# A change to a kernel

A Trainium2 kernel in raw Bass. Each change is traced through the code before it is run; then its result is given, and at the end why.

## The inputs

From the reference program:

~~~python
D_MODEL = 1024
BATCH = 1
SEQ = 256
DEPTH = 2
DEC_BATCH = 8
DEC_SEQ = 4
PAST_LEN = 2048
PAGE_SIZE = 128
N_EVEN = (DEPTH + 1) // 2
N_ODD = DEPTH // 2
RET_HEADS = 4
RET_DK = 128
RET_DV = 128
RET_WIDTH = RET_HEADS * RET_DK
RET_CHUNK = 128
ROPE_BASE = 10000.0
CONV_DIM = D_MODEL // 2
CONV_WIDTH = 3
AB_IN = 4 * RET_WIDTH + 3 * CONV_DIM
AB_OUT = RET_HEADS * RET_DV + CONV_DIM
HG_HEADS = 8
HG_DK = D_MODEL // HG_HEADS
HG_DV = D_MODEL // HG_HEADS
HG_DIM = HG_HEADS * HG_DK
HG_CHUNK = 64
PEER_HEADS = 8
PEER_DK = 256
N_KEYS = 128
N_EXPERTS = N_KEYS * N_KEYS
PEER_TOPK = 16
PEER_BLOCK = 128
NORM_EPS = 1e-6
kernel_name = 'retconv_hgrn2_peer_adaln_step'
_drawn_inputs = setup_inputs
def setup_inputs(seed: int = 0) -> dict:
    key = jax.random.key(seed)
    ks = jax.random.split(key, 24)
    D = D_MODEL
    def nrm(k, shape, s):
        return jax.random.normal(k, shape, jnp.float32) * s
    return {
        'x_prompt': nrm(ks[0], (BATCH, SEQ, D), 1.0),
        'x_sample': nrm(ks[1], (DEC_BATCH, DEC_SEQ, D), 1.0),
        'state_ret': nrm(ks[2], (N_EVEN, DEC_BATCH, RET_HEADS, RET_DK, RET_DV), 0.5),
        'state_conv': nrm(ks[3], (N_EVEN, DEC_BATCH, CONV_WIDTH - 1, CONV_DIM), 1.0),
        'state_hgrn': nrm(ks[4], (N_ODD, DEC_BATCH, HG_HEADS, HG_DK, HG_DV), 0.5),
        'c_prompt': nrm(ks[5], (BATCH, D), 1.0),
        'c_sample': nrm(ks[6], (DEC_BATCH, D), 1.0),
        'ada_w': nrm(ks[7], (DEPTH, D, 6 * D), 0.5 * D ** -0.5),
        'ada_b': nrm(ks[8], (DEPTH, 6 * D), 0.02),
        'norm_mix_g': 1.0 + nrm(ks[9], (DEPTH, D), 0.02),
        'norm_ffn_g': 1.0 + nrm(ks[10], (DEPTH, D), 0.02),
        'ab_w_in': nrm(ks[11], (N_EVEN, D, AB_IN), D ** -0.5),
        'ret_norm_g': 1.0 + nrm(ks[12], (N_EVEN, RET_HEADS, RET_DV), 0.02),
        'conv_w': nrm(ks[13], (N_EVEN, CONV_WIDTH, CONV_DIM), CONV_WIDTH ** -0.5),
        'ab_w_out': nrm(ks[14], (N_EVEN, AB_OUT, D), AB_OUT ** -0.5),
        'hg_w_in': nrm(ks[15], (N_ODD, D, 4 * HG_DIM), D ** -0.5),
        'hg_lower_bounds': nrm(ks[16], (DEPTH, HG_DIM), 0.1),
        'hg_norm_g': 1.0 + nrm(ks[17], (N_ODD, HG_HEADS, HG_DV), 0.02),
        'hg_w_out': nrm(ks[18], (N_ODD, HG_DIM, D), HG_DIM ** -0.5),
        'peer_wq': nrm(ks[19], (DEPTH, D, PEER_HEADS * PEER_DK), D ** -0.5),
        'peer_keys': nrm(ks[20], (DEPTH, PEER_HEADS, 2, N_KEYS, PEER_DK // 2), (PEER_DK // 2) ** -0.5),
        'peer_u': nrm(ks[21], (DEPTH, N_EXPERTS, D), D ** -0.5),
        'peer_v': nrm(ks[22], (DEPTH, N_EXPERTS, D), 0.5),
        'final_norm_g': 1.0 + nrm(ks[23], (D,), 0.02),
    }
def setup_inputs(seed=0):
    import zlib
    import numpy as np
    out = dict(_drawn_inputs(seed))
    spreads = {}
    factors = {'norm_ffn_g': 3.199, 'ret_norm_g': 7.177, 'hg_norm_g': 8.0, 'final_norm_g': 2.904}
    for name, (base, spread) in spreads.items():
        noise = np.random.default_rng([zlib.crc32(name.encode()), seed]).standard_normal(out[name].shape)
        drawn = base * np.exp(spread * noise) if base else spread * noise
        out[name] = __import__('jax').numpy.asarray(drawn.astype(out[name].dtype))
    for name, factor in factors.items():
        out[name] = (out[name] * factor).astype(out[name].dtype)
    return out
~~~

## The kernel

This version passes the check below. Parts that the changes do not touch are left out, as marked.

~~~python
from contextlib import ExitStack
import numpy as np
import concourse.bass as bass
from concourse import mybir
F32 = mybir.dt.float32
F32R = mybir.dt.float32r
U32 = mybir.dt.uint32
ALU = mybir.AluOpType
ACT = mybir.ActivationFunctionType
AX = mybir.AxisListType
P = 128
D_MODEL = 1024
KC = D_MODEL // P
T_PROMPT = 256
N_SEQ, L_SEQ = 8, 4
T_SAMPLE = N_SEQ * L_SEQ
T = T_PROMPT + T_SAMPLE
PAST_LEN = 2048
LAYERS = 2
RET_HEADS = 4
HG_HEADS = 8
# ... lines 22 to 24 left out
LISTS = 2 * PEER_HEADS
EPS = 1e-6
LOWEST = -3.0e38
NS = N_SEQ + 2
TILES = [(0, P), (P, P), (T_PROMPT, T_SAMPLE)]
# ... lines 30 to 35 stand in the diff
ROWS = 512
SECTIONS = [("ada0a", 16), ("ab_in", AB_IN), ("ada0b", 32), ("ab_out", OUT), ("wq0", WQ), ("u0", EXP), ("ada1", ADA),
            ("v0", EXP), ("hg_in", HG_IN), ("hg_out", OUT), ("wq1", WQ), ("u1", EXP), ("v1", EXP)]
COUNT = dict(SECTIONS)
FIRST, SPLIT, LINEAR = {}, {}, {}
# ... lines 41 to 46 left out
FOLLOWED = {"ab_out": "wq0", "wq0": "u0", "v0": "hg_in", "hg_in": "hg_out", "hg_out": "wq1", "wq1": "u1", "u1": "v1"}
TOKENS = 24
LOG_GAMMA = np.log(1.0 - 2.0 ** (-5.0 - np.arange(RET_HEADS)))
# ... lines 50 to 65 left out
def trunk(nc, t):
    with ExitStack() as ctx:
# ... lines 68 to 72 left out
        hs = sb("hs", [P, 2, KC, T], F32R)
        raw = sb("raw", [P, RING, D_MODEL])
        spl = sb("spl", [P, 2, 2, D_MODEL], F32R)
        mod = sb("mod", [P, ADA, NS])
# ... lines 77 to 82 left out
        rstd = sb("rstd", [P, T])
# ... lines 84 to 93 left out
        ret_gain = small[:, 32:36]
        hg_gain = small[:, 36:44]
# ... lines 96 to 115 left out
        proj0 = r0.take(AB_IN, T)
# ... lines 117 to 124 left out
        roped = r0.take(2 * RET_HEADS, T)
# ... lines 126 to 139 left out
        proj1 = r1.take(HG_IN, T)
# ... lines 141 to 180 left out
        amp = sb("amp", [P, KC, NS])
# ... lines 182 to 185 left out
        lin_free = sem("lin_free")
# ... lines 187 to 192 left out
        sq_ready, var_ready, std_ready = sem("sq_ready"), sem("var_ready"), sem("std_ready")
        h_ready, h_high, h_low = sem("h_ready"), sem("h_high"), sem("h_low")
# ... lines 195 to 198 left out
        sqo_ready, varo_ready, stdo_ready = sem("sqo_ready"), sem("varo_ready"), sem("stdo_ready")
# ... lines 200 to 218 left out
        def section(eng, name, step, first=False, groups=None):
# ... lines 220 to 233 left out
        def of_head(head, times, more):
            pair, j = head
            return pair * (2 * times) + (j * times + more)
        def after(name, i, s, ahead=1):
# ... lines 238 to 242 left out
        def _(sp):
            def load(name, src, before=None, groups_before=0):
                def step(i, s):
# ... lines 246 to 254 left out
                    sp.dma_start(raw[:, s, :], src[i * 4 + s]).then_inc(raw_landed[s], 16)
# ... lines 256 to 270 left out
        def _(pool):
            for dst, src in ((ident[:], t["ident"]), (ones[:], t["ones"]), (iota[:], t["iota"]),
                             (ada_b[:], t["ada_b"]), (norm_g[:], t["norm_g"]), (small[:, 32:64], t["gains"]),
                             (cs[:], t["c"])):
                pool.dma_start(dst, src).then_inc(const_landed, 16)
            pool.dma_start(x, t["x"]).then_inc(x_landed, 16)
            for dst, src in ((cos_t, t["cos"]), (sin_t, t["sin"]), (swap, t["swap"]), (q_decay, t["q_decay"]),
# ... lines 278 to 280 left out
                pool.dma_start(dst, src).then_inc(ret_tables, 16)
            def peer(l):
# ... lines 283 to 288 left out
                with pool.Fori(0, T // TOKENS) as i:
                    for g in range(TOKENS // 4):
                        n = i * (TOKENS // 4) + (T // 4 * l + g)
                        pool.wait_ge(second_ready, n + 1)
                        pool.tensor_tensor(apart[:, g % 2], iota[:, None, :].broadcast_to([P, 4, P]),
                                           choice[:, 1, bass.ds(i * TOKENS + 4 * g, 4)][:, :, None].broadcast_to([P, 4, P]),
                                           ALU.subtract).then_inc(apart_ready, 1)
                pool.wait_ge(half_done, 2 * (SPLIT[f"v{l}"] + KC + 1))
# ... lines 297 to 304 left out
            for dst, src in ((restart, t["restart"]), (lev_mask, t["lev_mask"]), (lev_masks[0:T_SAMPLE], t["lev_masks"]),
                             (h_seq_mask[0:T_SAMPLE], t["seq_mask"]), (bounds, t["bounds"])):
                pool.dma_start(dst, src).then_inc(hg_tables, 16)
# ... lines 308 to 314 left out
            with pool.Fori(0, HG_HEADS // 2 - 1) as pair:
                for j in range(2):
                    store_state((pair, j), j)
                    pool.wait_ge(s_stored[j], pair * 16 + 16)
# ... lines 319 to 321 left out
            for j in range(2):
                pool.wait_ge(s_stored[j], 16 * (HG_HEADS // 2))
# ... lines 324 to 332 left out
        def _(act):
            def high_half(number, group, slot, part):
                act.wait_ge(raw_landed[slot], (group + 1) * 16)
                if not (isinstance(number, int) and number < 2):
                    act.wait_ge(half_done, number * 2 + (part - 3))
                cols = slice(HALF * part, HALF * part + HALF)
                act.activation(spl[:, slot % 2, 0, cols], raw[:, slot, cols], ACT.Copy).then_inc(high_ready, 1)
# ... lines 340 to 346 left out
            def read_out(name, reader, groups, first=False):
# ... lines 348 to 355 left out
                section(act, name, step, first=first, groups=groups)
            def cond_row(g):
                act.wait_ge(ada_full, 4 * g + 4)
                act.activation(cond_rows[g % 2], ps[0:NS, 6 + g % 2, :], ACT.Copy).then_inc(ada_row, 2)
            def cond_column(g):
                act.wait_ge(ada_turned, 2 * g + 2)
                for q in range(4):
                    c = 4 * g + q
                    ins = act.activation(mod[:, c, :], ps[:, g % 2, NS * q:NS * q + NS], ACT.Identity, bias=ada_b[:, 0, c:c + 1])
                ins.then_inc(ada_read, 2)
            def conditioning(groups):
                for g in groups:
                    cond_row(g)
                    if g > groups[0]:
                        cond_column(g - 1)
                cond_column(groups[-1])
            def next_row(g, r):
                act.wait_ge(ada_full, g * 4 + 4)
                act.activation(half_rows, ps[0:NS, 0, 256 * r:256 * r + 256], ACT.Copy).then_inc(ada_row, 1)
            def next_column(g, r, chunk):
                act.wait_ge(ada_turned, g * 2 + (r + 1))
                for q in range(2):
                    c = chunk + (2 * r + q)
                    ins = act.activation(mod[:, bass.ds(c, 1), :].rearrange("p a n -> p (a n)"), ps[:, 1, NS * q:NS * q + NS],
                                         ACT.Identity, bias=ada_b[:, 1, bass.ds(c, 1)])
                ins.then_inc(ada_read, 1)
            def copy_out(name, dst, func, groups, first=False):
                def reader(i, s):
                    act.activation(dst[:, bass.ds(i * 4 + s, 1), :], ps[:, s % 2:s % 2 + 1, 0:T], func).then_inc(lin_free, 1)
                read_out(name, reader, groups, first)
            def only_split(name):
                section(act, name, lambda i, s: split_high(name, i, s))
            def norm(j):
                if j == 0:
# ... lines 390 to 401 stand in the diff
                act.wait_ge(state_stored, 64 if l == 0 else 80)
                copy_out(f"wq{l}", query, ACT.Copy, (0, WQ // 4))
                act.wait_ge(x_spilled, 16 * (l + 1))
                def expert_in(i, s):
                    act.activation(gates[:, bass.ds(i * 4 + s, 1), :], ps[:, s % 2:s % 2 + 1, 0:T], ACT.Gelu).then_inc(gelu_ready, 1)
                read_out(f"u{l}", expert_in, groups=(0, topk_row // 4))
                act.wait_ge(topk_done, l + 1)
                act.activation(rstd[:], rstd[:], ACT.Exp).then_inc(exped, 1)
                read_out(f"u{l}", expert_in, groups=(topk_row // 4, EXP // 4))
                if l == 0:
                    act.sem_inc(second_ready, 2)
                with act.Fori(0, T // TOKENS) as i:
                    for g in range(TOKENS // 4):
                        n = i * (TOKENS // 4) + (T // 4 * l + g)
                        act.wait_ge(apart_ready, n + 1)
                        act.activation(apart[:, g % 2], apart[:, g % 2].bitcast(F32), ACT.Square).then_inc(apart_squared, 1)
# ... lines 418 to 427 left out
                def weight_high(e, slot):
                    act.activation(hs[:, 0, bass.ds(slot, 1), :], gates[:, bass.ds(e, 1), :], ACT.Copy).then_inc(w_high, 1)
# ... lines 430 to 449 left out
            act.activation(swapped[:, 0:RET_HEADS, :], h[:, 0:RET_HEADS, :], ACT.Square).then_inc(sqo_ready, 1)
            for hd in range(RET_HEADS):
                act.wait_ge(varo_ready, hd + 1)
                act.activation(roped[:, hd, :], roped[:, hd, :], ACT.Sqrt).then_inc(stdo_ready, 1)
# ... lines 454 to 465 left out
            act.activation(logf, proj1[:, 8:16, :], ACT.Ln).then_inc(log_ready, 1)
            act.wait_ge(gates_ready, 1)
            def stage_head(head, slot):
                for k in range(3):
                    act.activation(stage[:, slot, k:k + 1, :], proj1[:, bass.ds(of_head(head, 1, 8 * k), 1), :], ACT.Copy).then_inc(staged, 1)
# ... lines 471 to 474 left out
            def tokens_out(head):
                for k, dst in enumerate((h_vtok, h_ktok)):
                    act.wait_ge(tok_full, of_head(head, 2, k + 1))
                    act.activation(dst[:, 0:2, :], ps[:, 6 + k, 0:2 * P].rearrange("p (c v) -> p c v", v=P), ACT.Copy)
                    act.activation(dst[0:32, 2, :], ps[0:32, 6 + k, 2 * P:3 * P], ACT.Copy).then_inc(tok_out, 1)
            def output_out(head):
                act.wait_ge(o_full, of_head(head, 1, 1))
                act.activation(h[:, bass.ds(of_head(head, 1, 0), 1), :], ps[:, 0:1, 0:T], ACT.Copy).then_inc(o_out, 1)
# ... lines 483 to 497 left out
            act.wait_ge(o_out, HG_HEADS)
            act.wait_ge(sqo_ready, 3)
            act.activation(logf, h, ACT.Square).then_inc(sqo_ready, 1)
            for hd in range(HG_HEADS):
                act.wait_ge(varo_ready, RET_HEADS + hd + 1)
                act.activation(proj1[:, 8 + hd, :], proj1[:, 8 + hd, :], ACT.Sqrt).then_inc(stdo_ready, 1)
            high_input(5)
            only_split("hg_out")
            peer(1)
            norm(4)
        @block.vector
        def _(dve):
            chained, taken = Tally(), Tally()
            def link(ins):
                chained.count()
                ins.then_inc(chain, 1)
                dve.wait_ge(chain, chained.at())
# ... lines 515 to 521 left out
            def low(number, slot):
                for part in range(2):
                    dve.wait_ge(high_ready, number * 2 + (part + 1))
                    cols = slice(HALF * part, HALF * part + HALF)
                    dve.tensor_tensor(spl[:, slot % 2, 1, cols], raw[:, slot, cols],
                                      spl[:, slot % 2, 0, cols].bitcast(F32), ALU.subtract).then_inc(low_ready, 1)
# ... lines 528 to 530 left out
            def only_split(name, first=False, groups=None):
                section(dve, name, lambda i, s: split_low(name, i, s), first=first, groups=groups)
            def mean_root(j):
                s = product()
                dve.tensor_scalar(rstd[:], s[:, 0:T], 1.0 / D_MODEL, None, ALU.mult).then_inc(glue_free, 1)
                released()
# ... lines 537 to 563 stand in the diff
                if k_static:
                    gp, gsq = gate[:, k, 0:1], gate[:, k, 1:9]
                else:
                    gp = mod[:, bass.ds(k + gate, 1), 0:1].rearrange("p a t -> p (a t)")
                    gsq = mod[:, bass.ds(k + gate, 1), 1:9].rearrange("p a t -> p (a t)")
                dve.scalar_tensor_tensor(out=xk[:, 0:T_PROMPT], in0=bank[:, 0:T_PROMPT], scalar=gp,
                                         in1=xk[:, 0:T_PROMPT], op0=ALU.mult, op1=ALU.add)
                dve.tensor_tensor(samp_tmp, bank[:, T_PROMPT:T].rearrange("p (s j) -> p s j", j=L_SEQ),
                                  gsq[:, :, None].broadcast_to([P, N_SEQ, L_SEQ]), ALU.mult).then_inc(freed, 1)
                dve.wait_ge(freed, freed_value)
                xs = xk[:, T_PROMPT:T].rearrange("p (s j) -> p s j", j=L_SEQ)
                return dve.tensor_tensor(xs, xs, samp_tmp, ALU.add)
            def project_out(name, gate):
                def step(i, s):
                    split_low(name, i, s)
                    dve.wait_ge(half_done, i * 8 + 2 * (SPLIT[name] + s + 1))
                    ins = add_to_x(i * 4 + s, False, ps[:, s % 2, :], gate, lin_free, i * 4 + (LINEAR[name] + s + 1))
# ... lines 581 to 584 left out
                dve.sem_inc(x_ready, 1)
            def retention():
                dve.wait_ge(ret_tables, 16 * 10)
                dve.wait_ge(lin_free, LINEAR["ab_out"])
                for c in range(2 * RET_HEADS):
                    s = product()
                    dve.tensor_tensor(swapped[:, c, :], s[:, 0:T], sin_t, ALU.mult).then_inc(glue_free, 1)
                link(dve.tensor_tensor(roped, proj0[:, 0:8, :], cos_t[:, None, :].broadcast_to([P, 8, T]), ALU.mult))
                released()
                dve.tensor_tensor(roped, roped, swapped, ALU.add).then_inc(roped_ready, 1)
                dve.wait_ge(roped_ready, 1)
                dve.tensor_tensor(qd, roped[:, 0:4, :], q_decay, ALU.mult).then_inc(qd_ready, 1)
# ... lines 597 to 600 left out
                dve.tensor_tensor(ret_vmask[:, :, :], vtok[0:32, 2, 0:1, :].broadcast_to([T_SAMPLE, N_SEQ, P]),
                                  seq_mask[0:32, :, None].broadcast_to([T_SAMPLE, N_SEQ, P]), ALU.mult).then_inc(vmask_ready, 1)
                for c, (_, n) in enumerate(TILES):
                    s = product()
                    dve.tensor_tensor(ktok[0:n, c, :, :], s[0:n, :].rearrange("p (h v) -> p h v", v=P),
                                      key_decay[0:n, c, :, None].broadcast_to([n, RET_HEADS, P]), ALU.mult).then_inc(glue_free, 1)
# ... lines 607 to 615 left out
                for hd in range(RET_HEADS):
                    ins = dve.scalar_tensor_tensor(out=ret_s2[:, hd, :], in0=ret_s1[:, hd, :], scalar=float(np.exp(LOG_GAMMA[hd] * P)),
                                                   in1=s[:, hd * P:(hd + 1) * P], op0=ALU.mult, op1=ALU.add)
                ins.then_inc(glue_free, 1)
                for hd in range(RET_HEADS):
                    s = product()
                    dve.tensor_copy(h[:, hd, :], s[:, 0:T]).then_inc(glue_free, 1)
                for hd in range(RET_HEADS):
                    for half_seq in range(2):
                        s = product()
                        st = ret_state[:, 4 * half_seq:4 * half_seq + 4, hd, :]
                        dve.scalar_tensor_tensor(out=st, in0=st, scalar=float(np.exp(LOG_GAMMA[hd] * L_SEQ)),
                                                 in1=s.rearrange("p (q v) -> p q v", v=P), op0=ALU.mult, op1=ALU.add).then_inc(glue_free, 1)
                    if hd + 1 < RET_HEADS:
                        dve.tensor_tensor(ret_vmask[:, :, :], vtok[0:32, 2, hd + 1:hd + 2, :].broadcast_to([T_SAMPLE, N_SEQ, P]),
                                          seq_mask[0:32, :, None].broadcast_to([T_SAMPLE, N_SEQ, P]), ALU.mult).then_inc(vmask_ready, 1)
                released()
                dve.memset(conv_z[:, :, 0:2], 0.0)
                dve.tensor_tensor(conv_z[:, :, 2:], proj0[:, 20:24, 0:T_PROMPT], proj0[:, 24:28, 0:T_PROMPT], ALU.mult)
                for c in range(4):
                    cg = proj0[:, 20 + c, T_PROMPT:T].rearrange("p (s j) -> p s j", j=L_SEQ)
                    xin = proj0[:, 24 + c, T_PROMPT:T].rearrange("p (s j) -> p s j", j=L_SEQ)
                    ins = dve.tensor_tensor(conv_zs[:, c, :, 2:6], cg, xin, ALU.mult)
                link(ins)
                dve.tensor_copy(conv_tail, conv_z[:, :, T_PROMPT:T_PROMPT + 2])
                dve.tensor_copy(conv_tails, conv_zs[:, :, :, 4:6]).then_inc(state_ready, 1)
                def dst(c):
                    return h[:, 4 + c, 0:T_PROMPT], h[:, 4 + c, T_PROMPT:T].rearrange("p (s j) -> p s j", j=L_SEQ)
                for c in range(4):
                    a, b = dst(c)
                    dve.tensor_scalar(a, conv_z[:, c, 0:T_PROMPT], conv_w[:, 0, c:c + 1], None, ALU.mult)
                    ins = dve.tensor_scalar(b, conv_zs[:, c, :, 0:4], conv_w[:, 0, c:c + 1], None, ALU.mult)
                link(ins)
                for w in (1, 2):
                    for c in range(4):
                        a, b = dst(c)
                        dve.scalar_tensor_tensor(out=a, in0=conv_z[:, c, w:w + T_PROMPT], scalar=conv_w[:, w, c:c + 1],
                                                 in1=a, op0=ALU.mult, op1=ALU.add)
                        ins = dve.scalar_tensor_tensor(out=b, in0=conv_zs[:, c, :, w:w + 4], scalar=conv_w[:, w, c:c + 1],
# ... lines 655 to 661 stand in the diff
                for hd in range(heads):
                    s = product()
# ... lines 664 to 676 stand in the diff
                link(dve.tensor_tensor(lbt, bounds[:, 0, :], bounds[:, 1, :], ALU.max))
                dve.tensor_tensor(bounds, bounds, lbt[:, None, :].broadcast_to([P, 2, HG_HEADS]), ALU.subtract).then_inc(bound_in, 1)
                dve.wait_ge(bound_out, 1)
                link(dve.tensor_tensor(lbt, bounds[:, 0, :], bounds[:, 1, :], ALU.add))
                link(dve.reciprocal(lbt, lbt))
                link(dve.tensor_tensor(lb, bounds[:, 1, :], lbt, ALU.mult))
                link(dve.tensor_scalar(one_lb, lb, -1.0, 1.0, ALU.mult, ALU.add))
                for hd in range(HG_HEADS):
                    f = proj1[:, 8 + hd, :]
                    ins = dve.tensor_scalar(f, f, one_lb[:, hd:hd + 1], lb[:, hd:hd + 1], ALU.mult, ALU.add)
                ins.then_inc(keep_ready, 1)
                dve.wait_ge(log_ready, 1)
                dve.tensor_scalar(proj1[:, 8:16, :], proj1[:, 8:16, :], -1.0, 1.0, ALU.mult, ALU.add).then_inc(gates_ready, 1)
                def halves(v, m):
                    n = T_PROMPT if m > 2 else T
                    w = v[:, 0:n].rearrange("p (n m) -> p n m", m=2 * m)
                    return w[:, :, 0:m], w[:, :, m:2 * m], w[:, :, m - 1:m].broadcast_to([P, n // (2 * m), m])
                def distances(head, slot):
                    b = fac[:, slot, 8, :]
                    link(dve.tensor_tensor_scan(b, restart, logf[:, bass.ds(of_head(head, 1, 0), 1), :].rearrange("p a t -> p (a t)"), 0.0, ALU.mult, ALU.add))
                    for lev, m in enumerate(LEVELS):
                        b1, b2, mid = halves(b, m)
                        d1, d2, _ = halves(fac[:, slot, lev, :], m)
                        dve.tensor_tensor(d1, mid, b1, ALU.subtract)
                        dve.tensor_tensor(d2, b2, mid, ALU.subtract)
                    for lo, hi, m in ((0, T_PROMPT, P), (T_PROMPT, T, L_SEQ)):
                        bb = b[:, lo:hi].rearrange("p (n m) -> p n m", m=m)
                        dd = fac[:, slot, 7, lo:hi].rearrange("p (n m) -> p n m", m=m)
                        ins = dve.tensor_tensor(dd, bb[:, :, m - 1:m].broadcast_to([P, (hi - lo) // m, m]), bb, ALU.subtract)
# ... lines 706 to 717 left out
                def scores(head, slot):
                    dve.wait_ge(tok_out, of_head(head, 2, 1))
                    dve.tensor_tensor(h_vmask[0:32], h_vtok[0:32, 2:3, :].broadcast_to([T_SAMPLE, N_SEQ, P]),
                                      h_seq_mask[0:32, :, None].broadcast_to([T_SAMPLE, N_SEQ, P]), ALU.mult).then_inc(h_vm_ready, 1)
# ... lines 722 to 731 left out
                    dve.scalar_tensor_tensor(out=h_out[:, bass.ds(of_head(head, 1, 0), 1), :].rearrange("p a v -> p (a v)"), in0=h_s1,
                                             scalar=fac[:, slot, 8, T_PROMPT - 1:T_PROMPT], in1=s[:, P:2 * P], op0=ALU.mult, op1=ALU.add).then_inc(glue_free, 1)
                def update_states(head, slot):
# ... lines 735 to 743 left out
                    dve.sem_inc(s_updated, 1)
# ... lines 745 to 763 left out
                dve.sem_inc(state_ready, 1)
                dve.wait_ge(o_out, HG_HEADS)
            def topk(l):
# ... lines 767 to 777 left out
                for c in range(3):
                    lists = (LISTS, LISTS, 4)[c]
                    heads = lists // 2
# ... lines 781 to 854 left out
                dve.sem_inc(topk_done, 1)
# ... lines 856 to 859 left out
            def gate_picks(l):
                dve.wait_ge(exped, l + 1)
                for c in range(3):
                    heads = (8, 8, 2)[c]
                    ins = dve.tensor_reduce(sums_of[c][:, 0:heads], best_of[c], AX.X, ALU.add)
                link(ins)
                for c in range(3):
                    ins = dve.reciprocal(sums_of[c][:, 0:(8, 8, 2)[c]], sums_of[c][:, 0:(8, 8, 2)[c]])
                link(ins)
                for c in range(3):
                    heads = (8, 8, 2)[c]
                    ins = dve.tensor_tensor(pick_of[c][:, 2, :].rearrange("p (h k) -> p h k", k=TOPK), best_of[c],
                                            sums_of[c][:, 0:heads, None].broadcast_to([P, heads, TOPK]), ALU.mult)
                ins.then_inc(picks_ready, 1)
            def turn_picks(l):
# ... lines 875 to 878 left out
                for q in range(3):
                    ins = dve.transpose(choice[:, q, T_PROMPT:T], pick_of[2][:, q, :])
                link(ins)
                released()
                dve.sem_inc(choice_ready, 1)
            def weigh(l):
                if l == 0:
                    dve.sem_inc(gate_free, 2)
# ... lines 887 to 897 left out
                    firsts(i, 0)
                    for g in range(1, TOKENS // 4):
                        firsts(i, g)
                        apply(i, g - 1)
                    apply(i, TOKENS // 4 - 1)
# ... lines 903 to 910 stand in the diff
                group = topk(l)
                middle = topk_row // 4 + 1
                only_split(f"u{l}", groups=(group, middle))
                gate_picks(l)
                only_split(f"u{l}", groups=(middle, EXP // 4))
# ... lines 916 to 920 left out
                def weight_low(e, slot):
                    dve.tensor_tensor(hs[:, 1, slot, :], gates[:, bass.ds(e, 1), :].rearrange("p a t -> p (a t)"),
                                      hs[:, 0, slot, :].bitcast(F32), ALU.subtract).then_inc(w_low, 1)
# ... lines 924 to 932 left out
                dve.wait_ge(x_back, 16 * (l + 1))
                for k in range(KC):
                    chained.count()
                    ins = add_to_x(k, True, ps[:, k, :], amp, chain, chained.at())
                    link(ins)
# ... lines 938 to 960 stand in the diff
            link(dve.tensor_tensor(h, x, rstd[:, None, :].broadcast_to([P, KC, T]), ALU.mult))
            dve.tensor_tensor(h, h, final_gain[:, :, None].broadcast_to([P, KC, T]), ALU.mult).then_inc(y_ready, 1)
        @block.tensor
        def _(pe):
            made = Tally()
            def bank():
                n = 2 + made.static() % 4
                if made.static() >= 4 or made.i is not None:
                    pe.wait_ge(glue_free, made.at(-3))
                made.count()
                return ps[:, n, :]
            def three(out, slot, cols, high, low, start, stop):
# ... lines 973 to 984 stand in the diff
                                    k == 0, k == KC - 1)
                        if k % 4 == 3:
                            ins.then_inc(half_done, 1)
                section(pe, name, step, first=first, groups=groups)
            def condition(out, group):
                for k in range(KC):
                    if k % 2 == 0:
                        pe.wait_ge(raw_landed[k // 2], (group + 1) * 16)
                    ins = pe.matmul(out, cs[:, k, :], raw[:, k // 2, ROWS * (k % 2):ROWS * (k % 2) + ROWS],
                                    start=k == 0, stop=k == KC - 1)
# ... lines 995 to 1008 left out
                ins.then_inc(ada_turned, 2)
            def turn(g, r):
                pe.wait_ge(ada_row, g * 2 + (r + 1))
                pe.wait_ge(ada_read, g * 2 + r)
                for q in range(2):
# ... lines 1014 to 1022 stand in the diff
                pe.wait_ge(sqo_ready, k)
                for hd in range(heads):
                    s = bank()
                    pe.matmul(s[:, 0:T], ones[:], src[:, hd, :], start=True, stop=True).then_inc(glue_full, 1)
            def retention():
                pe.wait_ge(ret_tables, 16 * 10)
                pe.wait_ge(lin_free, LINEAR["ab_out"])
                for c in range(2 * RET_HEADS):
                    s = bank()
                    pe.matmul(s[:, 0:T], swap, proj0[:, c, :], start=True, stop=True).then_inc(glue_full, 1)
                for t0, n in TILES:
                    s = bank()
                    for hd in range(RET_HEADS):
                        ins = pe.transpose(s[0:n, hd * P:hd * P + P], proj0[:, 8 + hd, t0:t0 + n], ident[:])
# ... lines 1037 to 1040 left out
                for t0, n in TILES:
                    s = bank()
                    for hd in range(RET_HEADS):
                        ins = pe.transpose(s[0:n, hd * P:hd * P + P], roped[:, 4 + hd, t0:t0 + n], ident[:])
                    ins.then_inc(glue_full, 1)
                for t0, n in TILES:
                    s = bank()
                    for hd in range(RET_HEADS):
                        ins = pe.matmul(s[0:n, hd * n:hd * n + n], roped[:, 4 + hd, t0:t0 + n], roped[:, hd, t0:t0 + n], start=True, stop=True)
# ... lines 1050 to 1052 left out
                for c in range(2):
                    s = bank()
                    for hd in range(RET_HEADS):
# ... lines 1056 to 1080 left out
            def hgrn():
                def head_products(head, slot):
# ... lines 1083 to 1092 left out
                    for c in range(2):
                        for g in range(2):
                            s = bank()
                            for lev in range(4 * g, 4 * g + 4):
                                lo = (lev - 4 * g) * P
                                ins = pe.matmul(s[:, lo:lo + P], *factors(lev, slice(c * P, c * P + P)), start=True, stop=True)
                            ins.then_inc(glue_full, 1)
                    s = bank()
                    for k, lev in enumerate((5, 6, 7)):
                        ins = pe.matmul(s[0:32, 32 * k:32 * k + 32], *factors(lev, slice(T_PROMPT, T)), start=True, stop=True)
# ... lines 1103 to 1116 left out
                    for lev in range(3):
                        pe.matmul(o[:, T_PROMPT:T], h_vtok[0:32, 2, :], h_atts[0:32, lev, :], start=lev == 0, stop=False, skip_group_check=True)
                    for q in range(N_SEQ):
                        lo = T_PROMPT + L_SEQ * q
                        ins = pe.matmul(o[:, lo:lo + L_SEQ], s_in[:, slot, q, :], qe[:, slot, lo:lo + L_SEQ],
                                        start=False, stop=q == N_SEQ - 1, skip_group_check=True)
# ... lines 1123 to 1127 left out
                    pe.wait_ge(o_out, of_head(head, 1, 1))
                with pe.Fori(0, HG_HEADS // 2) as pair:
                    made.enter(pair, 16)
                    for j in range(2):
                        head_products((pair, j), j)
# ... lines 1133 to 1140 stand in the diff
                    for g in range(4):
                        s = bank()
                        for j in range(4 * g, 4 * g + 4):
                            lo = (j - 4 * g) * P
                            ins = pe.matmul(s[:, lo:lo + P], query[:, j, t0:t0 + n], keys[:, j, :], start=True, stop=True)
                        ins.then_inc(glue_full, 1)
                s = bank()
                for j in range(LISTS):
                    g, lo = 32 * (j // 4), (j % 4) * P
                    ins = pe.matmul(s[g:g + 32, lo:lo + P], query[:, j, T_PROMPT:T], keys[:, j, :], start=True, stop=True)
                ins.then_inc(glue_full, 1)
                middle = topk_row // 4 + 3
                linear(f"u{l}", hs, first=l == 0, read=gelu_ready, read_before=EXP * l, groups=(0, middle))
# ... lines 1154 to 1159 left out
                linear(f"u{l}", hs, read=gelu_ready, read_before=EXP * l, groups=(middle, EXP // 4))
                pe.wait_ge(gelu_ready, EXP * (l + 1))
                pe.wait_ge(choice_ready, l + 1)
                if l == 0:
                    pe.sem_inc(onehot_free, 8)
# ... lines 1165 to 1182 left out
                def expert_out(i, s):
                    e = 4 * i + s if isinstance(i, int) else None
                    pe.wait_ge(w_low, i * 4 + (EXP * l + s + 1))
                    for k in range(KC):
                        if k % 4 == 0:
                            pe.wait_ge(low_ready, i * 8 + (2 * (SPLIT[f"v{l}"] + s) + k // 4 + 1))
                        ins = three(ps[:, k, 0:T], s % 2, slice(k * P, k * P + P), hs[:, 0, s % 2, :], hs[:, 1, s % 2, :],
# ... lines 1190 to 1192 left out
                section(pe, f"v{l}", expert_out, first=True)
                pe.wait_ge(x_ready, 2 * l + 2)
            pe.wait_ge(const_landed, 16 * 7)
            pe.wait_ge(c_silu, 1)
            for g in range(4):
                condition_first(g, start=g == 0)
# ... lines 1199 to 1219 stand in the diff
    f = np.float32
    half = P // 2
    inv = (1.0 / (f(10000.0) ** np.linspace(0.0, 1.0, half, dtype=f))).astype(f)
    step = np.concatenate([np.arange(T_PROMPT), np.tile(np.arange(L_SEQ), N_SEQ) + PAST_LEN]).astype(f)
    ang = (step[:, None] * inv[None, :]).astype(f)
# ... lines 1225 to 1227 left out
    in_chunk = np.concatenate([np.arange(T_PROMPT) % P, np.tile(np.arange(L_SEQ), N_SEQ)])
    lg = LOG_GAMMA
    q_decay = np.broadcast_to(np.exp(lg[:, None] * (in_chunk + 1.0))[None], (P, RET_HEADS, T)).astype(f)
    rel = rows[None, :] - rows[:, None]
    att = (np.where(rel >= 0, np.exp(lg[:, None, None] * np.maximum(rel, 0)), 0.0) * SCALE).transpose(1, 0, 2).astype(f)
    same = (rows[:32, None] // L_SEQ == rows[None, :32] // L_SEQ)
    att_s = (np.where((rel[:32, :32] >= 0) & same, np.exp(lg[:, None, None] * np.maximum(rel[:32, :32], 0)), 0.0) * SCALE)
    key = np.zeros((P, 3, RET_HEADS))
    key[:, 0:2] = (np.exp(lg[None, :] * (P - 1.0 - rows[:, None])) * SCALE)[:, None, :]
    key[:32, 2] = np.exp(lg[None, :] * (L_SEQ - 1.0 - rows[:32, None] % L_SEQ)) * SCALE
    seq_mask = (rows[:32, None] // L_SEQ == np.arange(N_SEQ)[None, :]).astype(f)
    restart = np.broadcast_to((in_chunk != 0).astype(f), (P, T)).copy()
# ... lines 1240 to 1243 left out
    return {
        "ident": np.eye(P, dtype=f), "ones": np.ones((P, P), f), "iota": np.broadcast_to(np.arange(P, dtype=f), (P, P)).copy(),
# ... lines 1246 to 1275 left out
    ins = {
        "x": xt.T.reshape(KC, P, T).transpose(1, 0, 2),
        "c": c.T.reshape(KC, P, NS).transpose(1, 0, 2),
        "state_ret": np.asarray(state_ret)[0].transpose(2, 0, 1, 3),
        "state_conv": np.asarray(state_conv)[0].reshape(N_SEQ, 2, 4, P).transpose(3, 2, 0, 1),
        "state_hgrn": np.asarray(state_hgrn)[0].transpose(2, 1, 0, 3),
# ... lines 1282 to 1311 left out
~~~

## The check

Each version is built for the chip and then run in the instruction-level simulator with its race detector on. The run must end, and the outputs must be finite and agree with the reference within bounds. A version can fail by a data race, a semaphore race, a deadlock, NaN or inf, wrong values, a read of memory that it has not written, or a refusal by the build. The simulator fills memory that was never written with NaN and refuses most reads of bytes that still belong to an earlier tile. The race detector takes semaphore waits and drains, with what follows from them, as order. Queue order serves between TensorE's matmuls and transposes, except in the row-tile case below; on another engine it does not order a compute instruction's write after an earlier compute instruction's read, whatever the distance. It also counts as data races, when nothing orders them, two engines on one PSUM bank and 32-partition quadrant, reads included; two matmuls from different row tiles of one tiling mode into one bank and quadrant; and two Pool instructions in which different Q7 cores both read or both write the same 16 partitions, the cores being counted from each operand's start partition. A wait on an engine's compute instruction covers its earlier compute instructions. Most reads of SBUF or PSUM bytes last written under another tensor's name are refused, padding included.

## Change 1, to the kernel above

~~~diff
--- before.py
+++ after.py
@@ -30,6 +30,7 @@
 LEVELS = [64, 32, 16, 8, 4, 2, 1]
 N_LEV = len(LEVELS)
 SCALE = float(P) ** -0.5
+PAIRS = KC // 2
 RING = 4
 HALF = D_MODEL // 2
 ADA, AB_IN, OUT, WQ, EXP, HG_IN = 48, 28, 8, 16, 128, 32
@@ -390,12 +391,14 @@
                     act.wait_ge(x_landed, 16)
                 else:
                     act.wait_ge(x_ready, j)
-                act.activation(h, x, ACT.Square).then_inc(sq_ready, 1)
+                for c in range(PAIRS):
+                    act.activation(h[:, 2 * c:2 * c + 2, :], x[:, 2 * c:2 * c + 2, :], ACT.Square).then_inc(sq_ready, 1)
                 act.wait_ge(var_ready, j + 1)
                 act.activation(rstd[:], rstd[:], ACT.Sqrt).then_inc(std_ready, 1)
             def high_input(k):
-                act.wait_ge(h_ready, k)
-                act.activation(hs[:, 0, :, :], h, ACT.Copy).then_inc(h_high, 1)
+                for c in range(PAIRS):
+                    act.wait_ge(h_ready, PAIRS * (k - 1) + c + 1)
+                    act.activation(hs[:, 0, 2 * c:2 * c + 2, :], h[:, 2 * c:2 * c + 2, :], ACT.Copy).then_inc(h_high, 1)
             def peer(l):
                 norm(2 * l + 1)
                 high_input(3 * l + 3)
@@ -537,27 +540,31 @@
                 dve.tensor_scalar(rstd[:], rstd[:], EPS, None, ALU.add).then_inc(var_ready, 1)
                 dve.wait_ge(std_ready, j + 1)
                 link(dve.reciprocal(rstd[:], rstd[:]))
-            def norm(j):
+            def norm(j, k):
                 l, part = j // 2, 24 * (j % 2)
                 gain = norm_g[:, j, :, None].broadcast_to([P, KC, NS])
                 link(dve.tensor_scalar(amp[:], mod[:, part + 8:part + 16, :], 1.0, None, ALU.add))
                 link(dve.tensor_tensor(amp[:], amp[:], gain, ALU.mult))
                 mean_root(j)
-                link(dve.tensor_tensor(h, x, rstd[:, None, :].broadcast_to([P, KC, T]), ALU.mult))
-                hs_view = h[:, :, T_PROMPT:T].rearrange("p k (s j) -> p k s j", j=L_SEQ)
-                for k in range(KC):
-                    dve.tensor_scalar(h[:, k, 0:T_PROMPT], h[:, k, 0:T_PROMPT], amp[:, k, 0:1], mod[:, part + k, 0:1],
-                                      ALU.mult, ALU.add)
-                    per_seq = amp[:, k, 1:9, None].broadcast_to([P, N_SEQ, L_SEQ])
-                    ins = dve.tensor_tensor(hs_view[:, k], hs_view[:, k], per_seq, ALU.mult)
-                link(ins)
-                for k in range(KC):
-                    per_seq = mod[:, part + k, 1:9, None].broadcast_to([P, N_SEQ, L_SEQ])
-                    ins = dve.tensor_tensor(hs_view[:, k], hs_view[:, k], per_seq, ALU.add)
-                ins.then_inc(h_ready, 1)
-            def low_input(k):
-                dve.wait_ge(h_high, k)
-                dve.tensor_tensor(hs[:, 1, :, :], h, hs[:, 0, :, :].bitcast(F32), ALU.subtract).then_inc(h_low, 1)
+                by_seq = h[:, :, T_PROMPT:T].rearrange("p k (s j) -> p k s j", j=L_SEQ)
+                for c in range(PAIRS):
+                    pair = slice(2 * c, 2 * c + 2)
+                    link(dve.tensor_tensor(h[:, pair, :], x[:, pair, :], rstd[:, None, :].broadcast_to([P, 2, T]), ALU.mult))
+                    for n in (2 * c, 2 * c + 1):
+                        dve.tensor_scalar(h[:, n, 0:T_PROMPT], h[:, n, 0:T_PROMPT], amp[:, n, 0:1], mod[:, part + n, 0:1],
+                                          ALU.mult, ALU.add)
+                        ins = dve.tensor_tensor(by_seq[:, n], by_seq[:, n], amp[:, n, 1:9, None].broadcast_to([P, N_SEQ, L_SEQ]), ALU.mult)
+                    link(ins)
+                    for n in (2 * c, 2 * c + 1):
+                        ins = dve.tensor_tensor(by_seq[:, n], by_seq[:, n], mod[:, part + n, 1:9, None].broadcast_to([P, N_SEQ, L_SEQ]), ALU.add)
+                    ins.then_inc(h_ready, 1)
+                    if c > 0:
+                        low_input(k, c - 1)
+                low_input(k, PAIRS - 1)
+            def low_input(k, c):
+                dve.wait_ge(h_high, PAIRS * (k - 1) + c + 1)
+                pair = slice(2 * c, 2 * c + 2)
+                dve.tensor_tensor(hs[:, 1, pair, :], h[:, pair, :], hs[:, 0, pair, :].bitcast(F32), ALU.subtract).then_inc(h_low, 1)
             def add_to_x(k, k_static, bank, gate, freed, freed_value):
                 xk = x[:, k, :] if k_static else x[:, bass.ds(k, 1), :]
                 xk = xk if k_static else xk.rearrange("p a t -> p (a t)")
@@ -655,7 +662,7 @@
                                                        in1=b, op0=ALU.mult, op1=ALU.add)
                     link(ins)
                 link(dve.tensor_tensor(h[:, 4:8, :], h[:, 4:8, :], proj0[:, 16:20, :], ALU.mult))
-            def head_norm(heads, mean, gate, gain, k):
+            def head_norm(heads, mean, gate, gain, norms, k):
                 dve.sem_inc(sqo_ready, 1)
                 link(dve.tensor_tensor(gate, gate, gain[:, :, None].broadcast_to([P, heads, T]), ALU.mult))
                 link(dve.tensor_tensor(gate, gate, h[:, 0:heads, :], ALU.mult))
@@ -664,13 +671,19 @@
                     dve.tensor_scalar(mean[:, hd, :], s[:, 0:T], 1.0 / P, EPS, ALU.mult, ALU.add).then_inc(glue_free, 1)
                     released()
                     dve.sem_inc(varo_ready, 1)
-                for hd in range(heads):
-                    dve.wait_ge(stdo_ready, k + hd)
-                    link(dve.reciprocal(mean[:, hd, :], mean[:, hd, :]))
-                    ins = dve.tensor_tensor(h[:, hd, :], gate[:, hd, :], mean[:, hd, :], ALU.mult)
-                link(ins)
+                for c in range(PAIRS):
+                    pair = slice(2 * c, 2 * c + 2)
+                    if 2 * c < heads:
+                        dve.wait_ge(stdo_ready, norms + 2 * c + 2)
+                        link(dve.reciprocal(mean[:, pair, :], mean[:, pair, :]))
+                        dve.tensor_tensor(h[:, pair, :], gate[:, pair, :], mean[:, pair, :], ALU.mult).then_inc(h_ready, 1)
+                    else:
+                        dve.sem_inc(h_ready, 1)
+                    if c > 0:
+                        low_input(k, c - 1)
+                low_input(k, PAIRS - 1)
+                dve.wait_ge(h_low, PAIRS * k)
                 dve.sem_inc(mixer_done, 1)
-                dve.sem_inc(h_ready, 1)
             def hgrn():
                 dve.wait_ge(hg_tables, 16 * 5)
                 dve.wait_ge(lin_free, LINEAR["hg_out"])
@@ -903,8 +916,7 @@
                 dve.wait_ge(gate_free, (T // 4) * (l + 1) + 2)
                 dve.sem_inc(w_ready, T // 4)
             def peer(l):
-                norm(2 * l + 1)
-                low_input(3 * l + 3)
+                norm(2 * l + 1, 3 * l + 3)
                 only_split(f"wq{l}")
                 dve.wait_ge(state_stored, 64 if l == 0 else 80)
                 dve.tensor_copy(amp[:], mod[:, 40:48, :])
@@ -938,23 +950,19 @@
                 dve.sem_inc(x_ready, 1)
             dve.wait_ge(ada_read, 2 * 4)
             low(0, 0)
-            norm(0)
-            low_input(1)
+            norm(0, 1)
             only_split("ab_in", first=True)
             retention()
             low(SPLIT["ab_out"], 0)
-            head_norm(RET_HEADS, roped[:, 0:RET_HEADS, :], proj0[:, 12:16, :], ret_gain, 1)
-            low_input(2)
+            head_norm(RET_HEADS, roped[:, 0:RET_HEADS, :], proj0[:, 12:16, :], ret_gain, 0, 2)
             dve.wait_ge(ada_read, 2 * 12)
             project_out("ab_out", 16)
             peer(0)
             dve.wait_ge(ada_read, 2 * 24)
-            norm(2)
-            low_input(4)
+            norm(2, 4)
             only_split("hg_in")
             hgrn()
-            head_norm(HG_HEADS, proj1[:, 8:16, :], proj1[:, 24:32, :], hg_gain, RET_HEADS + 1)
-            low_input(5)
+            head_norm(HG_HEADS, proj1[:, 8:16, :], proj1[:, 24:32, :], hg_gain, RET_HEADS, 5)
             project_out("hg_out", 16)
             peer(1)
             mean_root(4)
@@ -973,12 +981,14 @@
                 pe.matmul(out, spl[:, slot, 0, cols], high, start=start, stop=False, skip_group_check=True)
                 pe.matmul(out, spl[:, slot, 0, cols], low, start=False, stop=False, skip_group_check=True)
                 return pe.matmul(out, spl[:, slot, 1, cols], high, start=False, stop=stop, skip_group_check=True)
-            def linear(name, src, first=False, read=lin_free, read_before=None, groups=None):
+            def linear(name, src, first=False, read=lin_free, read_before=None, groups=None, entry=None):
                 m0 = LINEAR[name] if read_before is None else read_before
                 def step(i, s):
                     if not (isinstance(i, int) and 4 * i + m0 + s < 2):
                         pe.wait_ge(read, i * 4 + (m0 + s - 1))
                     for k in range(KC):
+                        if entry and s == 0 and k % 2 == 0:
+                            pe.wait_ge(h_low, PAIRS * (entry - 1) + k // 2 + 1)
                         if k % 4 == 0:
                             pe.wait_ge(low_ready, i * 8 + (2 * (SPLIT[name] + s) + k // 4 + 1))
                         ins = three(ps[:, s % 2, 0:T], s % 2, slice(k * P, k * P + P), src[:, 0, k, :], src[:, 1, k, :],
@@ -1014,9 +1024,10 @@
                     ins = pe.matmul(ps[:, 1, NS * q:NS * q + NS], half_rows[:, P * q:P * q + P], ident[0:NS, 0:NS], start=True, stop=True)
                 ins.then_inc(ada_turned, 1)
             def sum_squares(src, j):
-                pe.wait_ge(sq_ready, j + 1)
                 s = bank()
                 for k in range(KC):
+                    if k % 2 == 0:
+                        pe.wait_ge(sq_ready, PAIRS * j + k // 2 + 1)
                     ins = pe.matmul(s[:, 0:T], ones[:], src[:, k, :], start=k == 0, stop=k == KC - 1)
                 ins.then_inc(glue_full, 1)
             def head_squares(heads, src, k):
@@ -1133,8 +1144,7 @@
                 made.leave(HG_HEADS // 2)
             def peer(l):
                 sum_squares(h, 2 * l + 1)
-                pe.wait_ge(h_low, 3 * l + 3)
-                linear(f"wq{l}", hs)
+                linear(f"wq{l}", hs, entry=3 * l + 3)
                 pe.wait_ge(lin_free, LINEAR[f"wq{l}"] + WQ)
                 pe.wait_ge(keys_landed, 16 * (l + 1))
                 for t0, n in TILES[0:2]:
@@ -1199,21 +1209,17 @@
             turn_first(3)
             pe.wait_ge(ada_read, 2 * 4)
             sum_squares(h, 0)
-            pe.wait_ge(h_low, 1)
-            linear("ab_in", hs, first=True)
+            linear("ab_in", hs, first=True, entry=1)
             retention()
             head_squares(RET_HEADS, swapped, 2)
-            pe.wait_ge(h_low, 2)
             pe.wait_ge(ada_read, 2 * 12)
-            linear("ab_out", hs)
+            linear("ab_out", hs, entry=2)
             peer(0)
             sum_squares(h, 2)
-            pe.wait_ge(h_low, 4)
-            linear("hg_in", hs)
+            linear("hg_in", hs, entry=4)
             hgrn()
             head_squares(HG_HEADS, logf, 4)
-            pe.wait_ge(h_low, 5)
-            linear("hg_out", hs)
+            linear("hg_out", hs, entry=5)
             peer(1)
             sum_squares(h, 4)
 def tables():
~~~

### Trace

1. The diff in order.
 - `PAIRS = KC // 2` is 4.
 - ACT `norm`: Square of x into `h` in four pair chunks, `sq_ready` +1 each.
 - `high_input(k)`: four waits on `h_ready`, four copies into `hs[:, 0]`, `h_high` +1 each.
 - DVE `norm(j, k)`: per-pair writes of `h`, `h_ready` +1 per pair, with `low_input(k, c - 1)` interleaved.
 - `low_input(k, c)`: writes `hs[:, 1, pair]`, `h_low` +1.
 - `head_norm(..., norms, k)`: pair reciprocal and product, `h_ready` +1 per pair, a bare `dve.sem_inc(h_ready, 1)` for pairs past `heads`, low parts, a wait on `h_low`, then `mixer_done`.
 - Call sites: `peer` and the DVE main line.
 - PE `linear(entry=)`: waits on `h_low` per pair, replacing whole waits.
 - `sum_squares`: waits on `sq_ready` per pair. The PE call sites follow.

2. Squares. Norm j raises `sq_ready` from 4j to 4j+4. PE waits for `PAIRS * j + k // 2 + 1`: at j=0, 1 at k=0 and 4 at k=6; at j=2, 9 to 12; at j=4, 17 to 20. ACT is the only printed incrementer and its increments come from successive instructions on one strict FIFO. The first matmul may now run while ACT squares pair 1, but it reads only pair 0, so the bytes are disjoint.

3. DVE `norm`. Could it overwrite squares still being read? `mean_root` calls `product()` for the bank whose last matmul carries `glue_full`, after all eight reads of `h`. DVE writes pair 0 only after that. For c=0 the product is linked, then two channels are scaled, and `link(ins)` covers both multiplies before the adds. The second add carries `h_ready`; a wait on it covers the earlier channel and both prompt scalings. Pairs 1 to 3 repeat this on other rows.

4. The high and low pipeline in `norm`. With k=1, ACT waits for 1, 2, 3, 4 on `h_ready`; DVE waits for 1 to 4 on `h_high`; PE for 1 to 4 on `h_low`. With k=6 all run from 21 to 24. Is there a cycle? DVE publishes pair c before it waits for the high part of c-1, and ACT needs only `h_ready`. PE is not needed by either, so no cycle appears in the printed lines. All `h_ready` increments here are `then_inc` on engine instructions, so each count names its pair.

5. Entry of `linear`. Could PE write bank 0 or read `hs` earlier than allowed? At k=0 of s=0 the `h_low` wait for pair 0 precedes the first matmul. That low part follows `mean_root` or `head_norm`'s bank reads, so bank reads by DVE before it are covered. In later trips the same constants are already met. `section` is partly omitted, so its first-trip form cannot be read.

6. `head_norm` standard deviations. The old waits were `k + hd`, with k=1 and 5: counts 1 to 4, then 5 to 12. The new ones are `norms + 2 * c + 2`: 2, 4 for `norms=0`, and 6, 8, 10, 12 for `norms=4`. Each covers both heads of its pair.

7. `head_norm` for retention, heads=4, k=2. Before it, `h_ready` and `h_high` stand at 4. DVE runs:
 - c=0: product into `h[:, 0:2]`, increment to 5 on completion.
 - c=1: reciprocal linked, product into `h[:, 2:4]` with `.then_inc(h_ready, 1)`, not linked; then `low_input(2, 0)` waits for `h_high` 5 and issues its subtraction.
 - c=2: `dve.sem_inc(h_ready, 1)`, then `low_input(2, 1)` waits for `h_high` 6.
 - c=3: another `sem_inc`.

8. Is pair 1's increment certain to land before the `sem_inc` of c=2? The only wait between them is `h_high` 5, which ACT gives after copying pair 0; it needs only `h_ready` 5 and says nothing about pair 1's product. The subtraction in between is an engine instruction whose completion is not waited for either. The Trainium skill's PSUM page states that a sequencer-only semaphore operation waits for prior engine instructions to be dispatched, not completed, so its increment can fire while they run. This kernel elsewhere puts a wait before such an increment: `released()` before `dve.sem_inc(varo_ready, 1)`, and the removed `link(ins)` before `dve.sem_inc(h_ready, 1)`.

9. The consequence. ACT's wait for `h_ready` 6, meant for pair 1, can be met by pair 1's product or by the standalone increment of c=2. In the latter case ACT copies `h[:, 2:4]` while the product may still be writing it. The data of pairs 2 and 3 is not in question: `link(dve.tensor_tensor(h[:, 4:8, :], ...))` finished them earlier.

10. The rest. For hgrn, heads=8, the `else` branch never runs, so all increments come from products. `dve.wait_ge(h_low, PAIRS * k)` waits for 8 and 20, exactly the totals at those points, and its last low part covers the gate reads before `mixer_done`. ACT's steps before `high_input(2)` and the waits on `mixer_done` are omitted. New slices stay in SBUF, start at partition 0 and keep the dtypes, and `hs` is read through the same bitcast, so legality is unchanged.

11. Weighing. The counts, banks and pipeline close elsewhere. The retention `head_norm` leaves two unordered increments of `h_ready`, either of which can satisfy ACT's wait for 6. It is present on every run, in layer 0. A data race on `h[:, 2:4]` follows from the same hole, but the ambiguous wait is the more direct fault. The forecast is a semaphore race. What could save it is `sem_inc` being held behind earlier DVE completions, which the printed code does not assume.

Verdict before the run: it fails with a semaphore race (chance of passing: 14 in 100).

### Result

The version failed with a semaphore race.

~~~text
SemaphoreRace: Activation (I-1555) waits for semaphore $123 h_ready >= 6, which can be met by DVE (I-4089) (incremented it to 6) and also by DVE (I-4092) (incremented it to 7): on hardware the wait may pass after either.
~~~

## Trying a fix

Step 8 found it: ACT's wait for `h_ready` 6 can be met by I-4089, likely pair 1's product, or by I-4092, likely the `sem_inc` of c=2 (count 7). That increment needs a wait for the product's count; waiting only in the `else` branch leaves hgrn unchanged.

~~~diff
--- before.py
+++ after.py
@@ -679,4 +679,5 @@
                         dve.tensor_tensor(h[:, pair, :], gate[:, pair, :], mean[:, pair, :], ALU.mult).then_inc(h_ready, 1)
                     else:
+                        dve.wait_ge(h_ready, PAIRS * (k - 1) + c)
                         dve.sem_inc(h_ready, 1)
                     if c > 0:
~~~

With k=2 the new waits ask for 6 at c=2 and 7 at c=3. DVE's own earlier instructions supply both counts, so no cycle arises, and the increment to 7 now follows the product's completion. ACT then copies finished data. The remaining risk is a second fault: an omitted wait on `mixer_done` before `high_input(2)`, which could deadlock now that `mixer_done` follows the low parts. The repair probably passes. Chance of passing: 84 in 100.

The patched version passed the check.

The run confirms that the wait cures the fault, and that the deadlock over `mixer_done`, which the forecast feared from left-out lines, does not occur in the simulator; the patched version was not run on a chip. The four-pair pipeline stays. DVE's own increment at c=2 supplies the count that the wait at c=3 asks for, and no run shows whether the check would pass without that wait. No other printed bare increment of `h_ready` needs mending.

## Why change 1 failed

The deciding rule is that an increment which a wait did not count, but by which the wait can also be met, must be ordered after that wait or after the increments that it counted. The message rests on it, and the Trainium skill's PSUM page gives the chip's side: a bare increment waits for earlier engine instructions to be dispatched, not completed. By that rule a chip could let ACT copy unfinished data (not run). Before the change, one `h_ready` increment stood there, after `link(ins)`.

The trace in hindsight. The forecast of a semaphore race was right. Step 8 decided it, and steps 7 and 9 supply the counts. The result settles step 11's doubt whether `sem_inc` is held behind earlier DVE completions: the checker does not assume so. Step 5 left the first-trip form of `section` open and step 10 the omitted ACT lines and the waits on `mixer_done`; the patched version passed with those lines unchanged. The data race on `h[:, 2:4]` that step 11 names has the same root, and the added wait orders that copy in the patched version.

To carry over. When one semaphore is split into per-chunk counts and some chunks are signalled by a bare `sem_inc` instead of an instruction's `then_inc`, check that the bare increment is ordered after each wait for a lower count or after the increments which that wait counts. A wait on completion of the previous chunk's instruction, placed before the bare increment, gives the second.
